# A change to a kernel

A Trainium2 kernel in raw Bass. Each change is traced through the code before it is run; then its result is given, and at the end why.

## The inputs

From the reference program:

~~~python
D_MODEL = 1024
BATCH = 1
SEQ = 256
DEPTH = 2
MEM_LEN = 256
HEAD_DIM = 64
EPS = 1e-6
A_WIDTH = D_MODEL // 2
A_HEADS = A_WIDTH // HEAD_DIM
MOBA_BLOCK = 256
MOBA_TOPK = 3
MOBA_QCHUNK = 64
B_HEADS = 4
B_VW = D_MODEL // 4
B_DV = B_VW // B_HEADS
B_DK = B_DV // 2
B_KW = B_HEADS * B_DK
GATE_RANK = 16
GATE_TEMP = 16.0
GLA_CHUNK = 64
M_WIDTH = D_MODEL // 4
M_HEADS = 4
M_DH = M_WIDTH // M_HEADS
IN_SPLITS = (A_WIDTH, A_WIDTH, A_WIDTH, A_WIDTH,
             B_KW, B_KW, B_VW, B_VW, GATE_RANK,
             M_WIDTH, M_WIDTH)
IN_PROJ = sum(IN_SPLITS)
DEPTH_2 = 1
HG_HEADS = 8
HG_KDIM = 128
HG_VDIM = 128
HG_CHUNK = 64
HG_WIDTH_K = HG_HEADS * HG_KDIM
HG_WIDTH_V = HG_HEADS * HG_VDIM
MLA_HEADS = 8
MLA_Q_RANK = 384
MLA_KV_RANK = 256
MLA_NOPE = 128
MLA_ROPE = 64
MLA_VDIM = 128
MLA_QK_DIM = MLA_NOPE + MLA_ROPE
ROPE_THETA = 10000.0
Q_BLOCK = 128
N_BRANCH = 2
IN_COLS = sum(IN_SPLITS_2)
N_GROUPS = 8
EXPERTS_PER_GROUP = 8
TOP_K_IN_GROUP = 2
EXPERT_FF = 512
def setup_inputs(seed=0):
    out = dict(first_inputs(seed))
    for name, value in second_inputs(seed + 1).items():
        if name != "x":
            out[name + "_2"] = value
    return out
def setup_inputs(seed=0):
    import zlib
    import numpy as np
    out = dict(_drawn_inputs(seed))
    spreads = {}
    factors = {'g_pre': 4.266,
     'g_q_moba': 3.509,
     'g_k_moba': 7.122,
     'g_gla_out': 5.162,
     'g_mem': 8.0,
     'g_q_mem': 8.0,
     'g_k_mem': 7.326,
     'attn_norm_w_2': 3.013,
     'hg_out_norm_w_2': 21.8,
     'mla_q_norm_w_2': 8.0,
     'mla_kv_norm_w_2': 8.0,
     'router_group_b_2': 32.232,
     'router_expert_b_2': 46.352,
     'final_norm_w_2': 8.084,
     'hg_lower_bound_2': 4.0,
     'ffn_norm_w_2': 8.0,
     'router_group_w_2': 4.666,
     'router_expert_w_2': 4.92,
     'expert_w1_2': 4.604,
     'expert_w3_2': 4.298,
     'expert_w2_2': 4.328}
    for name, (base, spread) in spreads.items():
        noise = np.random.default_rng([zlib.crc32(name.encode()), seed]).standard_normal(out[name].shape)
        drawn = base * np.exp(spread * noise) if base else spread * noise
        out[name] = __import__('jax').numpy.asarray(drawn.astype(out[name].dtype))
    for name, factor in factors.items():
        out[name] = (out[name] * factor).astype(out[name].dtype)
    return out
~~~

## The kernel

This version passes the check below. Parts that the changes do not touch are left out, as marked.

~~~python
from collections import deque
from contextlib import ExitStack, nullcontext
import concourse.bass as bass
from concourse import mybir
F32 = mybir.dt.float32
I32 = mybir.dt.int32
F32R = mybir.dt.float32r
ALU = mybir.AluOpType
ACTF = mybir.ActivationFunctionType
AXX = mybir.AxisListType.X
D = 1024
NE = 64
# ... lines 13 to 26 left out
for _n, _w in [("U", 512), ("UX", 256), ("MB", 128), ("Dm", 384), ("CM", 384), ("HM", 4), ("invf", 32),
               ("ident", 128), ("Lt", 128), ("ones", 128), ("places", 32), ("seats", 32), ("tie", 64), ("S4", 32), ("eps", 1), ("one", 1)]:
    CS[_n] = (_at, _at + _w)
    _at += _w
NCS, MIXERS = _at, CS["ident"][0]
EXP_LN = "natural_log_exp_and_others"
SILU = "silu_and_others"
SIGMOID = "sigmoid_and_others"
TABLES = {ACTF.Exp: EXP_LN, ACTF.Ln: EXP_LN, ACTF.Silu: SILU, ACTF.Sin: SILU, ACTF.Sigmoid: SIGMOID}
# ... lines 36 to 42 stand in the diff
NRW = 6
GROUPS = ((0, 512), (2, 256), (3, 256))
def regions():
    for lev, blk in LEV:
        for a in range(0, 128, blk):
            yield lev, a, a + blk // 2, blk // 2
# ... lines 49 to 56 left out
    def mark(self, sem, *names):
        n = self.count[sem.name] = self.count.get(sem.name, 0) + 1
        self.newest = (sem, n)
        for k in names:
            if self.dry:
                assert k not in self.value, k
                self.value[k] = (sem, n)
            else:
                assert self.value[k] == (sem, n), k
        return sem
# ... lines 67 to 70 left out
    def at(self, *name):
        return (None, 0) if self.dry else self.value[name]
# ... lines 73 to 79 left out
    def wait_ge(self, sem, value):
        if sem is not None and self.met.get(sem.name, 0) < value:
            self.met[sem.name] = value
            self.e.wait_ge(sem, value)
class Nothing:
    def then_inc(self, sem, by):
        return self
# ... lines 87 to 96 left out
    def __init__(self, pool, only=None):
        self.pool, self.only, self.value = pool, only, None
# ... lines 99 to 104 left out
class Job:
    def __init__(self, engine, length, step, after, behind, takes, gives, spare, table, rank, n):
        self.engine, self.length, self.step, self.takes, self.gives = engine, length, step, takes, gives
        self.spare, self.table, self.rank, self.n = spare, table, rank, n
        self.after, self.behind, self.then, self.follow, self.left = after, behind, [], [], 0
        self.started = self.ended = None
class Plan:
    BEHIND = {"PE": 200, "ACT": 140, "DVE": 115, "SP": 3000}
    def __init__(self):
        self.jobs, self.order = [], {"PE": [], "ACT": [], "DVE": [], "SP": []}
        self.free = {"bank": deque((b, 0) for b in range(8)), "sq": deque(("sq", i, 0) for i in range(2)),
# ... lines 116 to 152 left out
    def run(self):
# ... lines 154 to 160 left out
        busy, table = dict.fromkeys(self.order, 0), [None]
# ... lines 162 to 208 left out
def streams(A):
    def rows(w):
# ... lines 211 to 235 left out
def order_of_work(uses):
    P = Plan()
    P.pieces, P.ends, P.final, P.scores = [], {}, {}, {}
    parts = []
    for u, (kind, _, k, n, _) in enumerate(uses):
# ... lines 241 to 250 left out
    done, hi, lo, used, cursor = {}, [], [], [], [0]
    def pe(length, *step, **more):
        return P.job("PE", length, *step, **more)
    def act(length, *step, **more):
        return P.job("ACT", length, *step, **more)
    def dve(length, *step, **more):
        return P.job("DVE", length, *step, **more)
    def a(n):
        return 55 + 0.84 * n
    def v(n):
        return 60 + 1.07 * n
# ... lines 262 to 265 left out
    TURN, TINY, TINY_ACT, GAP = 109, 195, 240, 60
    def bank(only=None):
        return Place("bank", only)
# ... lines 269 to 312 left out
    def piece(lhs, k, jobs, first, final, after=(), takes=(), spare=0):
# ... lines 314 to 320 left out
        P.final[lhs] = p
        return used[-1]
    def mult(lhs, jobs, ready):
        bs = banks(1 + max(j[3] for j in jobs))
        at = [(t, c0, n, bs[b], o) for t, c0, n, b, o in jobs]
        for k in range(8):
            one = piece(lhs, k, at, k == 0, k == 7, after=[done["T", ready, k // 2 * 2]], takes=bs if k == 0 else (), spare=1)
        return bs, one
    def turn(n, k2, *after, hi=()):
        B = bank()
# ... lines 331 to 338 left out
    def stats(n, *after):
        G = Place("row")
        after = {0: [load("x"), loads["x1"]], "mem": [load("mem")]}.get(n, []) + list(after)
# ... lines 342 to 344 left out
        done["rstd", n] = dve(5 * TINY, "stats end", n, after=[three], gives=[G])
    def heads(l, what, bs, final):
        n = 256 if what in ("qm", "mk") else 512
        rows = "mem" if what == "mk" else l
        sq, nt = [Place("sq"), Place("sq")], [Place("nt"), Place("nt")]
        more = 2 * a(256) if n == 256 else 0
        one = act(more + 2 * a(n), "heads sq", l, what, bs, sq, after=[final, done["rstd", rows] if more else None], takes=sq,
                  table=SILU if what == "qm" else None)
        G = Place("heads")
        two = dve(2 * v(n) + 2 * TINY, "heads sum", l, what, sq, after=[one, done["rstd", rows]], takes=[G], gives=sq)
        three = act(2 * TINY_ACT, "heads root", l, what, after=[two], table=EXP_LN)
        four = dve(4 * TINY + 2 * v(n), "heads norm", l, what, bs, nt, after=[three], takes=nt, gives=[G, *bs])
        for t in range(2):
            B = bank()
            five = pe(n // 128 * TURN + GAP, "turn k", l, what, t, nt[t], B, after=[four], takes=[B], gives=[nt[t]])
            done[what, l, t] = act(a(n), "turn k", l, what, t, nt[t], B, after=[five], gives=[B])
        return one
    def attention(at, n, after):
        kind = at[0]
# ... lines 364 to 366 left out
        for i in range(n):
            if i % 2 == 0:
                pair = banks(2)
                scores = pe({"mem": 4 * 216, "moba": 2 * 330, "mla": 2 * 650 + 660}[kind] + GAP, "score pair", at, i, *pair,
# ... lines 371 to 373 left out
            if kind == "mem":
                one = dve(v(512), "scores", at, i, B, after=[scores])
                two = act(2 * a(256) + 300, "exp", at, i, after=[one, turned[i - nP] if i >= nP else None], gives=[B],
                          table=EXP_LN)
            else:
                one = dve(v(384) + v(128) + v(256), "scores", at, i, B, after=[scores, exps[i - 2] if i >= 2 else None],
                          gives=[B])
                two = act(a(128) + a(256) + 350, "exp", at, i, after=[one, turned[i - nP] if i >= nP else None], table=EXP_LN)
            exps.append(two)
            C = bank()
            three = pe(wide // 128 * TURN + GAP, "turn p", at, i, C, after=[two], takes=[C])
            turned.append(three)
            four = act(a(wide), "turn p", at, i, C, after=[three, valued[i - 2] if i >= 2 else None], gives=[C])
            O = bank()
            five = pe((4 if kind == "mem" else 3) * 220 + GAP, "values", at, i, O, after=[four, *after(-1)], takes=[O])
# ... lines 389 to 391 left out
    def gla(l):
        kept = []
        for t in range(2):
            DX, B, E, K, P0, P1, O = bank(), bank(), Place("E"), Place("K"), bank(), bank(), bank()
            Q = [Place("Q") for _ in range(4)]
            sq, G = Place("sq"), Place("gla")
            one = pe(2 * r(512) + 2 * r(128) + GAP, "gla decay", l, t, DX, B, after=[done["lf", l], done["kb", l], done["matrices"], *kept], takes=[DX, B], spare=1)
            two = act(a(512) + 2 * a(128), "gla exp", l, t, DX, B, E, after=[one, done.get(("kx", l))], takes=[E], gives=[B, DX],
                      table=EXP_LN)
            three = dve(3 * v(512) + v(128 if t == 0 else 512), "gla scale", l, t, E, K, Q,
                        after=[two, done["kb", l]], takes=[K, Q[0], Q[1]])
            done["kx" if t == 0 else "qx", l] = three
            four = pe(f(512) + 250 + GAP, "gla near", l, t, P0, P1, E, K, Q, after=[three], takes=[P0, P1], gives=[Q[0], Q[1]],
# ... lines 405 to 412 left out
            else:
                CX = bank()
                nine = pe(f(512) + GAP, "gla cross", l, CX, after=[three], takes=[CX])
                more = [act(a(512), "gla cross", l, CX, after=[nine], gives=[CX])]
            ten = pe((4 if t == 0 else 8) * 200 + GAP, "gla out", l, t, O, after=[eight, done["vb", l], *more], takes=[O])
            eleven = act(a(256), "gla sq", l, t, O, sq, after=[ten], takes=[sq])
            twelve = dve(v(256) + TINY, "gla sum", l, t, sq, after=[eleven], takes=[G], gives=[sq])
            thirteen = act(2 * TINY_ACT, "gla root", l, t, after=[twelve], table=EXP_LN)
            done["ob", l, t] = dve(4 * TINY + 2 * v(256), "gla norm", l, t, O, after=[thirteen, done["gb", l], done["rstd", "mem"]],
                                   gives=[O, G])
# ... lines 423 to 433 stand in the diff
                three = act(3 * 430, "decay log", l, sq, after=[two], table=EXP_LN)
                done["lf", l] = dve(3 * v(256), "decay end", l, sq, after=[three], gives=sq)
            elif q == "qkv":
                bs, final = mult(("h", l), [(None, 0, 128, 0, 0), (None, 128, 128, 0, 256), (0, 256, 256, 1, 0),
                                            (1, 256, 256, 1, 256)], l)
                done["vb", l] = act(2 * a(256), "qkv out", l, bs, after=[final, done["rstd", l]], gives=[bs[1]])
                done["kb", l] = dve(v(256) + v(1024), "qkv out", l, bs, after=[final], gives=[bs[0]])
# ... lines 441 to 447 left out
            elif q in ("q", "k", "qm"):
                bs, final = mult(("h", l), PAIR, l)
                first = heads(l, q, bs, final)
                if q == "qm":
                    if l == 0:
                        i = dve(4 * TINY, "sine", 1, after=[P.turns])
                        done["rope"] = act(a(64), "sine", 1, after=[i, first], table=SILU)
                    def there(i, l=l):
                        return [done["qm", l, t] for t in range(2)] + [done["mk", l, t] for t in range(2)] + done["moba", l]
                    done["mem att", l] = attention(("mem", l), 4, there)
                    turn(("o", l), 6, *done["mem att", l])
            elif q in ("ga", "va"):
                bs, final = mult(("h", l), PAIR, l)
                done[q, l] = act(2 * a(512) + (200 if q == "ga" else 0), q + " out", l, bs, after=[final, done["rstd", l]], gives=bs,
                                 table=SILU if q == "ga" else None)
                if l == 0 and q == "ga":
                    i = dve(4 * TINY, "sine", 0, after=[P.turns])
                    i = act(a(64), "sine", 0, after=[i, done["ga", 0]], table=SILU)
# ... lines 466 to 480 left out
        for k0 in (0, 2):
            one = dve(v(512), "gate a", l, k0, after=[done["ga", l], *done["moba", l][2 * k0:2 * k0 + 4]])
            turn(("o", l), k0, one)
        bs = [banks(2) for _ in range(2)]
# ... lines 485 to 501 left out
    two = act(a(1024), "bounds", after=[one], table=SIGMOID)
    bounds = dve(v(1024), "bounds end", after=[two])
    mixers = len(P.jobs)
    def group(half):
        bs, final = mult(("h", 2), PAIR, 2)
        sq, nt = [Place("sq"), Place("sq")], [Place("nt"), Place("nt")]
        one = act(2 * a(580), "f out", half, bs, sq, after=[final, done["rstd", 2]], takes=sq, gives=bs, table=SIGMOID)
        for t in range(2):
            done["fg", half, t] = two = dve(3 * v(512), "forget", half, t, sq[t], nt[t], after=[one, bounds], takes=[nt[t]])
            three = act(2 * a(512), "forget log", half, t, sq[t], after=[two], table=EXP_LN)
# ... lines 512 to 515 left out
        bs, final = mult(("h", 2), PAIR, 2)
        done["v", half] = act(2 * a(512), "i out", half, bs, after=[final, done["rstd", 2]], gives=bs)
        bs, final = mult(("h", 2), [(None, i * 128, 128, i // 2, i % 2 * 256) for i in range(4)], 2)
# ... lines 519 to 521 left out
        bs, final = mult(("h", 2), [(0, 0, n, 0, 0), (1, 0, n, 1, 0)], 2)
# ... lines 523 to 537 left out
    def up_projections():
        rows = [done["fg", g, t] for g in range(2) for t in range(2)]
# ... lines 540 to 606 left out
    B = bank()
# ... lines 608 to 617 left out
    before = P.jobs[mixers:]
    barrier = [P.job(e, 0, "end", "mixers", after=before, rank=9) for e in ("PE", "ACT", "DVE")]
    for half in range(2):
        bs, final = mult(("h", 2), PAIR, 2)
# ... lines 622 to 626 left out
    for name in ("sa", "sb"):
        for half in range(2):
            bs, final = mult(("h", 2), PAIR, 2)
            done[name, half] = act(2 * a(580), "gate out", name, half, bs, after=[final, *barrier], gives=bs, table=SIGMOID)
    h_free = used[-1]
    for half in range(2):
        bs, final = mult(("oa",), PAIR, "oa")
        done["ya", half] = dve(2 * v(512), "branch a", half, bs, after=[final, done["sa", half], *barrier], gives=bs)
    table = act(1, "table", after=[done["sb", 1]], table=EXP_LN)
# ... lines 636 to 643 left out
        bs, final = mult(("om",), PAIR, "om")
# ... lines 645 to 651 left out
        bs, final = mult(("y",), jobs, "y")
# ... lines 653 to 659 left out
    P.logits = bank(5)
    logits = []
    def late(c, k0, n):
        B = [bank() for _ in range(2 if c == 3 else n // 2)]
        one = pe(2 * n * TURN + GAP, "turn x", c, k0, n, B, after=[done["new x", 2, c], used[P.final["om",]]], takes=B)
# ... lines 665 to 669 left out
        logits.append(pe(4 * n * 111 + GAP, "logits", k0, n, P.logits, after=two, takes=[P.logits] if k0 == 0 else [],
# ... lines 671 to 681 left out
    act(2 * TINY_ACT, "mean x", after=[P.jobs[-1]], table=EXP_LN, rank=1)
    parts_x(3, 256)
    before = list(P.jobs)
# ... lines 685 to 687 left out
    P.run()
# ... lines 689 to 691 left out
def program(nc, A, out, cap=CAP):
    with ExitStack() as ctx:
# ... lines 694 to 703 left out
        def mem(kb, cols):
            a = int(kb * 256)
            return arena[:, a:a + cols]
        banks = [ctx.enter_context(nc.psum_tensor(f"ps{i}", [128, 512], F32)) for i in range(8)]
        def ps(B):
            return banks[B[0]]
# ... lines 710 to 722 left out
        pk = mem(136 + MIXERS / 256, NPK)
        late = mem(136 + (MIXERS + NPK) / 256, NCS - MIXERS)
        small = mem(148, 256)
        assert MIXERS + PK["gffn"][0] >= 2048 and NCS + NPK <= 10.75 * 256
        sqb = [mem(196 + 2 * i, 512) for i in range(2)]
        ntb = [mem(201 + 2 * i, 512) for i in range(2)]
# ... lines 729 to 734 stand in the diff
        spread, diag = mem(181, 256), mem(182, 256).rearrange("p (t c) -> p t c", t=2)
        memx = mem(72, 2048).rearrange("p (t d) -> p t d", t=2)
        mTr = rounded("mT_hi", 64, 8, 256), rounded("mT_lo", 96, 8, 256)
        mkT_ = [mem(a, 512).rearrange("p (j s) -> p j s", j=2) for a in (72, 64)]
        mv_ = [mem(a, 512).rearrange("p (t c) -> p t c", t=2) for a in (74, 66)]
        ga = mem(76, 1024).rearrange("p (t c) -> p t c", t=2)
        kbT = mem(80, 256)
        wgu = mem(81, 256)
        rbT = mem(82, 256)
        lfr = rounded("lfb_hi", 83, 2, 128), rounded("lfb_lo", 82, 2, 128)
        vb = mem(84, 512).rearrange("p (t c) -> p t c", t=2)
        gb = mem(86, 512).rearrange("p (t c) -> p t c", t=2)
# ... lines 747 to 805 left out
        SS = {n: sm(2) for n in (0, "mem", 1, 2, "cq", "ckv")}
        EV = {n: sm(2) for n in (0, "mem", 1, 2)}
        R2 = {n: sm(2) for n in (0, "mem", 1, 2)}
        SS["qm"], SS["mk"], SS["q"], SS["k"] = sm(8), sm(8), sm(16), sm(16)
# ... lines 810 to 826 left out
        ident = c("ident")
        assert CS["U"] == (0, 512) and CS["UX"] == (512, 768)
        UU = rounded("U_hi", 136, 1, 768)
        s_cst, s_mem, s_id, s_pk = sem("s_cst"), sem("s_ml"), sem("s_id"), sem("s_pk")
# ... lines 831 to 836 left out
        pe_mult, pe_turn, pe_full, pe_prob, pe_lin = (sem(n) for n in ("pe_mult", "pe_turn", "pe_full", "pe_prob", "pe_lin"))
        pe_moe, pe_x = sem("pe_moe"), sem("pe_x")
        act_hi, act_turned, act_out, act_norm, act_prob, act_lin = (
            sem(n) for n in ("act_hi", "act_turned", "act_out", "act_norm", "act_prob", "act_lin"))
        act_moe = sem("act_moe")
        dve_lo, dve_turned, dve_out, dve_norm, dve_prob, dve_lin = (
            sem(n) for n in ("dve_lo", "dve_turned", "dve_out", "dve_norm", "dve_prob", "dve_lin"))
# ... lines 844 to 850 left out
        mark, at, ever = book.mark, book.at, book.ever
# ... lines 852 to 931 left out
        HEADWISE = {"qm": (4, 256), "mk": (4, 256), "q": (8, 512), "k": (8, 512)}
# ... lines 933 to 946 left out
        def tensor(e):
            w = Waits(e)
            def room(B):
                b, n = B
                w.wait_ge(*ever("outA", b, n - 1))
                w.wait_ge(*ever("outV", b, n - 1))
            def turns(B, src, n, names):
                for j in range(n):
                    i = e.transpose(ps(B)[:, j * 128:j * 128 + 128], src[:, j * 128:j * 128 + 128], ident)
                i.then_inc(mark(pe_turn, ("in", *B), *names), 1)
            for kind, *s in plan.order["PE"]:
                if kind == "mult":
# ... lines 959 to 963 left out
                    for j, (t, c0, n, B, o) in enumerate(jobs):
                        if first and o == 0:
                            room(B)
# ... lines 967 to 978 left out
                elif kind == "turn":
                    n, k2, B = s
                    src = turned(n, k2)[0]
                    w.wait_ge(s_id, 16)
# ... lines 983 to 998 left out
                        w.wait_ge(*at("fin", ("mem", n[1]), 3))
                    else:
                        w.wait_ge(*at("gated", n[1], k2))
                    room(B)
                    for k in range(2):
                        for t in range(2):
# ... lines 1005 to 1010 stand in the diff
                    w.wait_ge(s_gu[l], 16)
                    room(B)
                    for t in range(2):
                        i = e.matmul(ps(B)[:, t * 128:t * 128 + 128], rbT[0:16, t * 128:t * 128 + 128],
                                     wgu[0:16, l * 128:l * 128 + 128], start=True, stop=True)
                    i.then_inc(mark(pe_full, ("in", *B)), 1)
                elif kind == "turn k":
                    l, what, t, nt, B = s
                    w.wait_ge(*at("normed", what, l, t))
                    room(B)
                    turns(B, ntb[nt[1]], HEADWISE[what][1] // 128, [("F", *nt)])
                elif kind == "score pair":
                    a, i, *bs = s
                    j = i // 2
                    rows = slice(0, 64), slice(64, 128)
                    if a[0] == "mem":
                        for what in ("qm", "mk"):
                            w.wait_ge(*at("qkT", what, a[1], 0))
                            w.wait_ge(*at("qkT", what, a[1], 1))
                        room(bs[0])
                        room(bs[1])
                        for t in range(2):
                            for r, B in zip(rows, bs):
# ... lines 1034 to 1037 left out
                    elif a[0] == "moba":
# ... lines 1039 to 1041 left out
                        room(bs[0])
                        room(bs[1])
                        for r, B in zip(rows, bs):
                            e.matmul(ps(B)[:, 0:128], qT[r, j, 0:128], kT1[r, j, 0:128], start=True, stop=True)
                        for r, B in zip(rows, bs):
                            e.matmul(ps(B)[:, 128:384], qT[r, j, 128:256], kT1[r, j, 0:256], start=True, stop=True).then_inc(
                                mark(pe_prob, ("in", *B)), 1)
                    else:
# ... lines 1050 to 1055 left out
                        for h, B in zip((i, i + 1), bs):
                            room(B)
# ... lines 1058 to 1061 left out
                        for r, B in zip(rows, bs):
                            e.matmul(ps(B)[:, 0:128], qpT[r, j, 0:128], kpT[r, 0:128], start=False, stop=True,
                                     skip_group_check=True)
                        for r, B in zip(rows, bs):
                            e.matmul(ps(B)[:, 128:384], qpT[r, j, 128:256], kpT[r, 0:256], start=False, stop=True,
                                     skip_group_check=True).then_inc(mark(pe_prob, ("in", *B)), 1)
                elif kind == "turn p":
# ... lines 1069 to 1071 left out
                    room(B)
                    turns(B, P, P.shape[1] // 128, [("pt", a, i)])
                elif kind == "values":
# ... lines 1075 to 1080 left out
                    room(B)
# ... lines 1082 to 1265 left out
                elif kind == "turn x":
# ... lines 1267 to 1270 left out
                    for t in range(2):
                        w.wait_ge(*at("new x", 2, c_, t))
                        for k in range(n):
# ... lines 1274 to 1276 left out
                            if t and k % each == each - 1:
                                i.then_inc(mark(pe_turn, ("in", *B)), 1)
# ... lines 1279 to 1403 left out
            for ex in range(NE - 1):
# ... lines 1405 to 1411 left out
                if ex == 9:
                    w.wait_ge(*at("mxr"))
                    w.wait_ge(*at("hid", ex - 1))
                    e.transpose(B6[0:1, 0:128], mxr, ident).then_inc(mark(pe_moe, ("worst",)), 1)
# ... lines 1416 to 1486 left out
        def scalar(e):
            w = Waits(e)
            table = [None]
            def use(want):
                if want != table[0]:
                    table[0] = want
                    e.preload_act_table_set(want)
            def run(o, i, f, scale=1.0, **more):
                if f in TABLES:
                    use(TABLES[f])
                return e.activation(o, i, f, scale=scale, **more)
            def copy(o, i, scale=1.0):
                return e.activation(o, i, ACTF.Copy, scale=scale)
# ... lines 1500 to 1502 left out
            def root(what, width, *key):
# ... lines 1504 to 1506 left out
                run(r0, ms, ACTF.Ln).then_inc(mark(act_norm), 1)
                w.wait_ge(*book.newest)
                run(r0, r0, ACTF.Exp, scale=-0.5).then_inc(mark(act_norm, ("r0", *key)), 1)
            def squared(B, sq, heads, dim, *key):
# ... lines 1511 to 1516 left out
                run(o, i, ACTF.Square).then_inc(mark(act_norm, ("squared", *key)), 1)
            use(EXP_LN)
            for kind, *s in plan.order["ACT"]:
                if kind == "stats sum":
                    n, = s
                    if n in (0, "mem"):
                        for arrived in (s_x if n == 0 else [s_mem]):
                            w.wait_ge(arrived, 16)
                        run(oG[:, 0, :], (x if n == 0 else memx)[:, 0, :], ACTF.Square, accum_out=SS[n][:, 0:1]).then_inc(
# ... lines 1526 to 1528 left out
                elif kind == "turn":
# ... lines 1530 to 1542 left out
                    else:
                        copy(hi[:, 0, :], i[:, 0, :], scale=gain[:, 0:1])
                        o = copy(hi[:, 1, :], i[:, 1, :], scale=gain[:, 1:2])
                    o.then_inc(mark(act_turned, ("Thi", n, k2)), 1)
                elif kind == "split":
# ... lines 1548 to 1560 left out
                    (hi, _), src = parts_of(q), columns(u, kp, half, n)
                    if uses[u][0] == "fold":
                        hi = in_runs(hi, n // 128)
                    o = copy(hi, src, scale=p(gain)[:, kp:kp + 1] if gain else 1.0)
                    o.then_inc(mark(act_hi, ("hi", q)), 1)
                elif kind == "gb out":
# ... lines 1567 to 1576 stand in the diff
                    use(EXP_LN)
                    w.wait_ge(s_cst, 48)
                    w.wait_ge(*at("z", l))
                    w.wait_ge(*ever("F", *sq[1][0:2], sq[1][2] - 1))
                    run(az, z, ACTF.Abs).then_inc(mark(act_norm), 1)
                    w.wait_ge(*book.newest)
                    run(az, az, ACTF.Exp, scale=-1.0).then_inc(mark(act_norm), 1)
                    w.wait_ge(*book.newest)
                    run(az, az, ACTF.Ln, bias=c("one")).then_inc(mark(act_norm, ("az", l)), 1)
                elif kind == "qkv out":
# ... lines 1587 to 1589 left out
                    for t in range(2):
                        o = copy(vb[:, t, :], ps(bs[1])[:, t * 256:t * 256 + 256], scale=R2[l][:, t:t + 1])
                    o.then_inc(mark(act_out, ("vb", l), ("outA", *bs[1])), 1)
                elif kind == "heads sq":
                    l, what, bs, sq = s
                    heads, n = HEADWISE[what]
                    if what == "mk":
                        w.wait_ge(*at("rstd", "row", "mem"))
                        for t in range(2):
                            w.wait_ge(*at("in", *bs[t]))
                            copy(mv_[l][:, t, :], ps(bs[t])[:, 256:512], scale=SS["mem"][:, t:t + 1]).then_inc(
                                mark(act_out, ("V", "mem", l, t)), 1)
                    if what == "qm":
                        use(SILU)
                        w.wait_ge(*at("rstd", "row", l))
                        for t in range(2):
                            w.wait_ge(*at("in", *bs[t]))
                            run(gm[:, t, :], ps(bs[t])[:, 256:512], ACTF.Silu, scale=SS[l][:, t:t + 1]).then_inc(
                                mark(act_out, ("gm", l, t)), 1)
                    for t in range(2):
                        squared(bs[t], sq[t], heads, 64, what, l, t)
                        book.also("outA", *bs[t])
# ... lines 1612 to 1614 left out
                elif kind == "ga out":
                    l, bs = s
                    use(SILU)
                    for t in range(2):
                        w.wait_ge(*at("in", *bs[t]))
                        run(ga[:, t, :], ps(bs[t])[:, :], ACTF.Silu, scale=SS[l][:, t:t + 1]).then_inc(
                            mark(act_out, ("ga", l, t), ("outA", *bs[t])), 1)
                elif kind == "va out":
                    l, bs = s
                    w.wait_ge(*at("rstd", "row", l))
                    for t in range(2):
                        w.wait_ge(*at("in", *bs[t]))
                        copy(va[:, t, :], ps(bs[t])[:, :], scale=SS[l][:, t:t + 1]).then_inc(
                            mark(act_out, ("V", "moba", l, t), ("outA", *bs[t])), 1)
                elif kind == "turn k":
                    l, what, t, nt, B = s
                    dst, gain = {"qm": (qmT, f"gqm{l}"), "mk": (mkT_[l], f"gkm{l}"), "q": (qT, f"gqa{l}"),
# ... lines 1632 to 1635 left out
                    copy(dst[:, :, t * 128:t * 128 + 128], ps(B)[:, 0:n * 128].rearrange("p (j s) -> p j s", j=n),
                         scale=g8[what, l] if (what, l) in g8 else p(gain)).then_inc(mark(act_turned, ("qkT", what, l, t), ("outA", *B)), 1)
                elif kind == "exp":
# ... lines 1639 to 1651 left out
                    src = ps(B) if a[0] == "mem" else place(a, i, "S")[0]
                    for j, (t, c0, m) in enumerate(SEGS[a[0]]):
                        o = run(P[:, c0:c0 + m], src[:, c0:c0 + m], ACTF.Exp, bias=nm[:, j:j + 1], accum_out=su[:, j:j + 1])
                    o.then_inc(mark(act_prob, ("exp", a, i), *([("outA", *B)] if a[0] == "mem" else [])), 1)
                elif kind == "turn p":
# ... lines 1657 to 1661 left out
                    copy(T, ps(B)[:, 0:T.shape[1]]).then_inc(mark(act_prob, ("pc", a, i), ("outA", *B)), 1)
                elif kind in ("gla exp", "hg exp"):
                    if kind == "gla exp":
                        l, t, DX, B, E = s
                        scale = 1.0 / 16.0
                    else:
                        g, t, h4, B, E = s
                        scale = 1.0
# ... lines 1670 to 1674 left out
                    run(o[:, 512:640], ps(B)[:, 0:128], ACTF.Exp, scale=-scale).then_inc(
                        mark(act_lin, ("e", *E), ("outA", *B)), 1)
                    if kind == "gla exp":
# ... lines 1678 to 1680 left out
                        run(EXb, ps(DX)[:, 0:128], ACTF.Exp, scale=scale).then_inc(
                            mark(act_lin, ("ex", l, t), ("outA", *DX)), 1)
                elif kind == "hg ex":
# ... lines 1684 to 1690 left out
                    run(scr[3], ps(DX)[:, :], ACTF.Exp).then_inc(mark(act_lin, ("ex2", g, t), ("outA", *DX)), 1)
                elif kind in ("gla collect", "hg collect"):
# ... lines 1693 to 1701 left out
                    o.then_inc(mark(act_lin, far, ("outA", *P1)), 1)
                elif kind == "gla cross":
                    l, CX = s
                    w.wait_ge(*at("in", *CX))
                    copy(attb[2], ps(CX)[:, :]).then_inc(mark(act_lin, ("ax", l), ("outA", *CX)), 1)
                elif kind == "hg cross":
# ... lines 1708 to 1710 left out
                    copy(scr[2], ps(CX)[:, :]).then_inc(mark(act_lin, ("ax2", g), ("outA", *CX)), 1)
# ... lines 1712 to 1723 left out
                elif kind == "sine":
# ... lines 1725 to 1727 left out
                    run((sinT, cosT)[i], rt[:, 128:192], ACTF.Sin).then_inc(mark(act_out, ("rope", i)), 1)
# ... lines 1729 to 1741 left out
                elif kind == "turn x":
                    k, B = s
                    w.wait_ge(*at("in", *B))
                    copy(hT[:, k, :], ps(B)[:, 0:256], scale=p("gffn")[:, k:k + 1]).then_inc(
# ... lines 1746 to 1748 left out
                elif kind == "bounds":
                    w.wait_ge(*at("lb", "gap"))
                    run(lb[:, 0, :], lb[:, 0, :], ACTF.Sigmoid).then_inc(mark(act_out, ("lb", 0)), 1)
                elif kind == "f out":
                    half, bs, sq = s
                    use(SIGMOID)
                    w.wait_ge(*at("rstd", "row", 2))
                    for t in range(2):
# ... lines 1757 to 1759 left out
                        run(sqb[sq[t][1]], ps(bs[t])[:, :], ACTF.Sigmoid, scale=SS[2][:, t:t + 1]).then_inc(
                            mark(act_out, ("f", half, t), ("outA", *bs[t])), 1)
                elif kind == "forget log":
# ... lines 1763 to 1765 left out
                    run(sqb[sq[1]], sqb[sq[1]], ACTF.Ln).then_inc(mark(act_out), 1)
                    w.wait_ge(*book.newest)
                    copy(logs(half, t, slice(0, 512))[0], sqb[sq[1]]).then_inc(mark(act_out, ("lf2 hi", half, t)), 1)
                elif kind == "spread":
                    B, = s
                    w.wait_ge(*at("in", *B))
                    copy(spread, ps(B)[:, 0:256]).then_inc(mark(act_out, ("spread",), ("outA", *B)), 1)
# ... lines 1773 to 1778 left out
                elif kind == "i out":
                    half, bs = s
                    w.wait_ge(*at("r2", 2))
                    for t in range(2):
                        w.wait_ge(*at("in", *bs[t]))
                        copy(v[:, t, half * 512:half * 512 + 512], ps(bs[t])[:, :], scale=R2[2][:, t:t + 1]).then_inc(
                            mark(act_out, ("v", half, t), ("outA", *bs[t])), 1)
                elif kind == "hq silu":
# ... lines 1787 to 1792 left out
                    i.then_inc(mark(act_out, ("hq", half)), 1)
                elif kind == "c sq":
                    what, bs, sq = s
                    n = 384 if what == "cq" else 256
                    for t in range(2):
# ... lines 1798 to 1800 left out
                        run(sqb[sq[t][1]][:, 0:n], ps(bs[t])[:, 0:n], ACTF.Square, accum_out=SS[what][:, t:t + 1]).then_inc(
# ... lines 1802 to 1810 left out
                elif kind == "qn":
# ... lines 1812 to 1815 left out
                    copy(qnT[:, half * 4 + h:half * 4 + h + 2, :].rearrange("p h s -> p (h s)"), ps(B)[:, :],
                         scale=192.0 ** -0.5).then_inc(mark(act_out, ("qn", half * 4 + h), ("outA", *B)), 1)
                elif kind == "turn qp":
                    half, t, nt, B = s
                    w.wait_ge(*at("in", *B))
                    copy(qpT[:, half * 2:half * 2 + 2, t * 128:t * 128 + 128],
                         ps(B)[:, 0:256].rearrange("p (j s) -> p j s", j=2), scale=192.0 ** -0.5).then_inc(
# ... lines 1823 to 1835 left out
                elif kind == "hg gate":
                    half, bs, sq = s
                    use(SILU)
                    for t in range(2):
                        w.wait_ge(*ever("F", *sq[t][0:2], sq[t][2] - 1))
                        w.wait_ge(*at("in", *bs[t]))
                        run(sqb[sq[t][1]], ps(bs[t])[:, :], ACTF.Silu, scale=SS[2][:, t:t + 1]).then_inc(
                            mark(act_out, ("hg silu", half, t), ("outA", *bs[t])), 1)
                elif kind == "gate out":
# ... lines 1845 to 1847 left out
                    for t in range(2):
                        w.wait_ge(*at("in", *bs[t]))
                        run((sa if name == "sa" else sb_)[:, t, half * 512:half * 512 + 512], ps(bs[t])[:, :],
                            ACTF.Sigmoid, scale=SS[2][:, t:t + 1]).then_inc(mark(act_out, (name, t, half), ("outA", *bs[t])), 1)
# ... lines 1852 to 1855 left out
            w.wait_ge(*at("rstd", "row", 3))
# ... lines 1857 to 1862 left out
            run(gx, gx, ACTF.Exp).then_inc(mark(act_moe, ("gx exp",)), 1)
            w.wait_ge(*at("es"))
            run(es, es, ACTF.Exp).then_inc(mark(act_moe, ("es exp",)), 1)
# ... lines 1866 to 1869 left out
            for ex in range(NE):
# ... lines 1871 to 1878 left out
                run(sil[ex % 2], B6[:, 0:128], ACTF.Silu).then_inc(mark(act_moe, ("sil", ex)), 1)
# ... lines 1880 to 1889 left out
            def end_root(t):
                ms, r0 = (o[:, t:t + 1] for o in guess["late"])
                w.wait_ge(*at("ms", "end", t))
                run(r0, ms, ACTF.Ln).then_inc(mark(act_norm), 1)
                w.wait_ge(*book.newest)
                run(r0, r0, ACTF.Exp, scale=-0.5).then_inc(mark(act_norm, ("r0", "end", t)), 1)
# ... lines 1896 to 1901 left out
            for t in range(2):
                w.wait_ge(*at("rstd", "end", t))
                w.wait_ge(*at("weighed", t))
                copy(done_[:, t, 0:512], weighed[:, t, :], scale=SS["end"][:, t:t + 1]).then_inc(mark(act_out, ("out", t, 0)), 1)
            w.wait_ge(*at("flag"))
            over = e.value_load(flagi[0:1, 0:1])
            with e.If(over > 0):
                w.wait_ge(*at("out", 1, 1))
                e.preload_act_table_set(SILU)
                for n in range(2 * NE):
# ... lines 1912 to 1915 left out
                    e.activation(H1s, B4[:, :], ACTF.Silu, scale=SS[3][:, n % 2:n % 2 + 1]).then_inc(fa_silu, 1)
                e.preload_act_table_set(EXP_LN)
                w.wait_ge(fv_sum, 4 * NE)
                for t in range(2):
                    e.activation(mem(188 + 4 * t, 1024), x[:, t, :], ACTF.Square, accum_out=SS["end"][:, t:t + 1]).then_inc(fa_norm, 1)
                ms, r0 = guess["late"]
                w.wait_ge(fv_norm, 1)
                e.activation(r0, ms, ACTF.Ln).then_inc(fa_norm, 1)
                w.wait_ge(fa_norm, 3)
                e.activation(r0, r0, ACTF.Exp, scale=-0.5).then_inc(fa_norm, 1)
            e.end_ifs()
        def vector(e):
            w = Waits(e)
            def copy(o, i):
                return e.tensor_copy(o, i)
# ... lines 1931 to 1954 left out
            def rsqrt(what, ss, *key):
# ... lines 1956 to 1963 left out
                tt(ss, ss, r0, ALU.mult).then_inc(mark(dve_norm, ("rstd", *key)), 1)
# ... lines 1965 to 2001 left out
            for kind, *s in plan.order["DVE"]:
# ... lines 2003 to 2033 left out
                elif kind == "turn":
# ... lines 2035 to 2044 left out
                    o.then_inc(mark(dve_turned, ("T", n, k2), ("outV", *B)), 1)
                elif kind == "split":
                    q, = s
                    u, kp, n, part = plan.pieces[q]
                    hi, lo = parts_of(q)
                    w.wait_ge(*at("hi", q))
                    src, gain = columns(u, kp, part, n), uses[u][4]
                    if uses[u][0] == "fold":
                        o = tt(in_runs(lo, n // 128), src, in_runs(hi.bitcast(F32), n // 128), ALU.subtract)
                    elif gain:
                        o = stt(lo, src, p(gain)[:, kp:kp + 1], hi.bitcast(F32), ALU.mult, ALU.subtract)
# ... lines 2056 to 2065 stand in the diff
                    w.wait_ge(*at("in", *B))
                    for q in sq:
                        w.wait_ge(*ever("F", *q[0:2], q[2] - 1))
                    w.wait_ge(*at("rstd", "row", l))
                    for t in range(2):
                        o = stt(z[:, t * 128:t * 128 + 128], ps(B)[:, t * 128:t * 128 + 128], SS[l][:, t:t + 1], p(f"bz{l}"),
                                ALU.mult, ALU.add)
                    o.then_inc(mark(dve_out, ("z", l), ("outV", *B)), 1)
# ... lines 2074 to 2084 left out
                elif kind == "qkv out":
# ... lines 2086 to 2089 left out
                    stt(qh, bc(ps(bs[0])[:, 0:256], 1, 4), 32.0 ** -0.5, bc(c("HM"), 2, 256), ALU.mult, ALU.mult).then_inc(
                        mark(dve_out, ("qb", l), ("outV", *bs[0])), 1)
                elif kind == "heads sum":
                    l, what, sq = s
                    n, rows = HEADWISE[what][0], "mem" if what == "mk" else l
# ... lines 2095 to 2097 left out
                    w.wait_ge(*at("ev", rows))
                    mean("heads", ss, 64, what, l, eps=EV[rows])
                elif kind == "heads norm":
# ... lines 2101 to 2104 left out
                    for t in range(2):
                        w.wait_ge(*at("outA", *bs[t]))
                        w.wait_ge(*ever("F", *nt[t][0:2], nt[t][2] - 1))
                        tt(heads_of(ntb[nt[t][1]][:, 0:width], n), heads_of(ps(bs[t])[:, 0:width], n),
                           bc(ss[:, t * n:t * n + n], 2, 64), ALU.mult).then_inc(
                            mark(dve_norm, ("normed", what, l, t), ("outV", *bs[t])), 1)
                elif kind == "scores":
# ... lines 2112 to 2122 left out
                    if a[0] != "mem":
# ... lines 2124 to 2130 left out
                        o.then_inc(mark(dve_prob, ("outV", *B)), 1)
                        w.wait_ge(*book.newest)
                    if a[0] == "mem":
                        total(nm, src[:, :].rearrange("p (t m) -> p t m", t=2), ALU.max, negate=True).then_inc(
                            mark(dve_prob, ("mx", a, i), ("outV", *B)), 1)
# ... lines 2136 to 2139 left out
                elif kind == "values":
# ... lines 2141 to 2156 left out
                    o.then_inc(mark(dve_prob, ("fin", a, i), ("outV", *B)), 1)
                elif kind == "gate a":
                    l, k0 = s
                    cs = slice(k0 * 128, k0 * 128 + 256)
                    w.wait_ge(*at("ga", l, 0))
                    w.wait_ge(*at("ga", l, 1))
                    w.wait_ge(*at("fin", ("moba", l), 2 * k0 + 3))
                    tt(oG[:, :, cs], oG[:, :, cs], ga[:, :, cs], ALU.mult).then_inc(mark(dve_prob, ("gated", l, k0)), 1)
# ... lines 2165 to 2200 left out
                elif kind in ("gla collect", "hg collect"):
# ... lines 2202 to 2206 left out
                    tt(att.rearrange("p (h i) -> p h i", h=4), ps(P0)[:, :].rearrange("p (h i) -> p h i", h=4),
                       bc(c("MB"), 1, 4), ALU.mult).then_inc(mark(dve_lin, near, ("outV", *P0)), 1)
# ... lines 2209 to 2212 left out
                elif kind == "gla norm":
# ... lines 2214 to 2216 left out
                    w.wait_ge(*at("outA", *O))
# ... lines 2218 to 2220 left out
                    w.wait_ge(*at("gb", l))
                    tt(o, o, gb[:, t, :], ALU.mult).then_inc(mark(dve_lin, ("ob", l, t)), 1)
# ... lines 2223 to 2226 left out
                elif kind == "hg norm":
# ... lines 2228 to 2230 left out
                    w.wait_ge(*at("outA", *O))
                    tt(heads_of(oG[:, t, g * 512:g * 512 + 512], 4), heads_of(ps(O)[:, :], 4), bc(ss, 2, 128),
                       ALU.mult).then_inc(mark(dve_lin, ("og", g, t), ("outV", *O)), 1)
# ... lines 2234 to 2303 left out
                elif kind == "turn x":
                    k0, n, B = s
                    w.wait_ge(*at("in", *B))
                    tt(hT[:, k0:k0 + n, :], ps(B)[:, 0:256 * n].rearrange("p (k s) -> p k s", k=n), bc(p("gffn")[:, k0:k0 + n], 2, 256),
                       ALU.mult).then_inc(mark(dve_turned, *[("T", 3, k0 + k) for k in range(n)], ("outV", *B)), 1)
# ... lines 2309 to 2347 left out
                elif kind == "spread":
                    w.wait_ge(*at("rstd", "row", 2))
# ... lines 2350 to 2366 left out
                elif kind == "c norm":
# ... lines 2368 to 2370 left out
                    for t in range(2):
                        w.wait_ge(*at("outA", *bs[t]))
# ... lines 2373 to 2379 left out
                            rotate(heads_of(ps(bs[t])[:, 256:320], 1), heads_of(kr[:, 0:64], 1), 1, t, ("outV", *bs[t]),
                                   factor=SS[2][:, t:t + 1])
                            w.wait_ge(*book.newest)
                            copy(kr[:, 64:128], kr[:, 0:64]).then_inc(mark(dve_out, ("nckv", t)), 1)
                elif kind == "turn cq":
                    t, nt, B = s
                    w.wait_ge(*at("in", *B))
                    tt(cqT[:, :, t * 128:t * 128 + 128], ps(B)[:, 0:384].rearrange("p (k s) -> p k s", k=3),
                       bc(p("gcq"), 2, 128), ALU.mult).then_inc(mark(dve_turned, ("cq", t), ("outV", *B)), 1)
                elif kind == "turn ckv":
                    t, nt, B = s
                    w.wait_ge(*at("in", *B))
                    tt(ckvT[:, :, t * 128:t * 128 + 128], ps(B)[:, 0:256].rearrange("p (k s) -> p k s", k=2),
                       bc(p("gckv"), 2, 128), ALU.mult).then_inc(mark(dve_turned, ("ckv", t), ("outV", *B)), 1)
# ... lines 2394 to 2415 left out
                elif kind == "branch b":
                    half, bs = s
                    cs = slice(half * 512, half * 512 + 512)
                    for t in range(2):
                        w.wait_ge(*at("in", *bs[t]))
                        w.wait_ge(*at("sb", t, half))
                        tt(sb_[:, t, cs], sb_[:, t, cs], ps(bs[t])[:, :], ALU.mult).then_inc(mark(dve_out, ("outV", *bs[t])), 1)
# ... lines 2423 to 2435 left out
            stt(SS[3], SS[3], 1.5, r0, ALU.add, ALU.mult).then_inc(mark(dve_norm, ("rstd", "row", 3)), 1)
# ... lines 2437 to 2587 left out
            def end_rsqrt(t):
# ... lines 2589 to 2595 left out
                tt(ss, ss, r0, ALU.mult).then_inc(mark(dve_norm, ("rstd", "end", t)), 1)
# ... lines 2597 to 2653 left out
        def sync(e):
# ... lines 2655 to 2688 left out
            e.dma_start(late[:, 0:128], A["cst"][:, MIXERS:MIXERS + 128]).then_inc(s_id, 16)
# ... lines 2690 to 2747 left out
        for engine in (tensor, scalar, vector, sync):
# ... lines 2749 to 2834 left out
~~~

## The check

Each version is built for the chip and then run in the instruction-level simulator with its race detector on. The run must end, and the outputs must be finite and agree with the reference within bounds. A version can fail by a data race, a semaphore race, a deadlock, NaN or inf, wrong values, a read of memory that it has not written, or a refusal by the build. The simulator fills memory that was never written with NaN and refuses most reads of bytes that still belong to an earlier tile. The race detector takes semaphore waits and drains, with what follows from them, as order. Queue order serves between TensorE's matmuls and transposes, except in the row-tile case below; on another engine it does not order a compute instruction's write after an earlier compute instruction's read, whatever the distance. It also counts as data races, when nothing orders them, two engines on one PSUM bank and 32-partition quadrant, reads included; two matmuls from different row tiles of one tiling mode into one bank and quadrant; and two Pool instructions in which different Q7 cores both read or both write the same 16 partitions, the cores being counted from each operand's start partition. A wait on an engine's compute instruction covers its earlier compute instructions. Most reads of SBUF or PSUM bytes last written under another tensor's name are refused, padding included.

## Change 1, to the kernel above

~~~diff
--- before.py
+++ after.py
@@ -36,7 +36,7 @@
 LEV = [(1, 32), (2, 64), (3, 128)]
 ORDER = (("gb", "qkv", "mem0", "mem1", "q", "k", "va", "ga", "qm"),
          ("gb", "qkv", "q", "k", "va", "ga", "qm"))
-COLS = {"gb": (2560, 2944), "qkv": (2048, 2560), "qm": (2832, 3344), "ga": (1536, 2048),
+COLS = {"gb": (2560, 2832), "qkv": (2048, 2560), "qm": (2832, 3344), "ga": (1536, 2048),
         "q": (0, 512), "k": (512, 1024), "va": (1024, 1536)}
 PLANES = (0, 1, 2, 3, 4, 5, 6, 7)
 BY_TURN = ((4, 5), (0, 1), (2, 3), (6, 7))
@@ -423,11 +423,14 @@
     def layer(l):
         for q in ORDER[l]:
             if q == "gb":
-                bs, final = mult(("h", l), [(0, 0, 256, 0, 0), (1, 0, 256, 0, 256), (None, 256, 128, 1, 0)], l)
+                bs, final = mult(("h", l), [(0, 0, 272, 0, 0), (1, 0, 272, 1, 0)], l)
                 if l == 0:
                     stats(0, used[2])
-                done["gb", l] = act(2 * a(256), "gb out", l, bs, after=[final, done["rstd", l]], gives=[bs[0]], table=SILU)
-                rb = dve(v(256), "gb out", l, bs, after=[final], gives=[bs[1]])
+                rb = dve(2 * v(16), "rb out", l, bs, after=[final])
+                done["gb", l] = act(2 * a(256), "gb out", l, bs, after=[final, rb, done["rstd", l]], gives=bs, table=SILU)
+                B = bank()
+                rb = pe(2 * 70 + GAP, "turn rb", l, B, after=[rb], takes=[B])
+                rb = dve(v(256), "turn rb", l, B, after=[rb], gives=[B])
                 B, sq = bank(), [Place("sq"), Place("sq")]
                 one = pe(4 * 160, "decay", l, B, sq, after=[rb], takes=[B, *sq])
                 two = dve(2 * v(128), "decay", l, B, sq, after=[one, done["rstd", l]], gives=[B])
@@ -729,6 +732,7 @@
         scr = [mem(184 + 2 * i, 512) for i in range(6)]
         asm = mem(205.25, 32)
         squares = mem(205.5, 6)
+        rbs = mem(205.625, 32).rearrange("p (t c) -> p t c", t=2)
         rope = mem(200, 256)
         cosT, sinT = rope[:, 0:64], rope[:, 64:128]
         rt = mem(149, 256)
@@ -1005,6 +1009,14 @@
                             i = e.transpose(ps(B)[:, k * 256 + t * 128:k * 256 + t * 128 + 128],
                                             src[:, t, (k2 + k) * 128:(k2 + k) * 128 + 128], ident)
                     i.then_inc(mark(pe_turn, ("in", *B)), 1)
+                elif kind == "turn rb":
+                    l, B = s
+                    w.wait_ge(s_id, 16)
+                    w.wait_ge(*at("rb rows", l))
+                    room(B)
+                    for t in range(2):
+                        i = e.transpose(ps(B)[0:16, t * 128:t * 128 + 128], rbs[:, t, :], ident)
+                    i.then_inc(mark(pe_turn, ("in", *B)), 1)
                 elif kind == "decay":
                     l, B, _ = s
                     w.wait_ge(*at("rb", l))
@@ -1567,10 +1579,11 @@
                     l, bs = s
                     use(SILU)
                     w.wait_ge(*at("rstd", "row", l))
-                    w.wait_ge(*at("in", *bs[0]))
-                    for t in range(2):
-                        o = run(gb[:, t, :], ps(bs[0])[:, t * 256:t * 256 + 256], ACTF.Silu, scale=SS[l][:, t:t + 1])
-                    o.then_inc(mark(act_out, ("gb", l), ("outA", *bs[0])), 1)
+                    for t in range(2):
+                        w.wait_ge(*at("rb rows", l))
+                        w.wait_ge(*at("in", *bs[t]))
+                        o = run(gb[:, t, :], ps(bs[t])[:, 0:256], ACTF.Silu, scale=SS[l][:, t:t + 1])
+                    o.then_inc(mark(act_out, ("gb", l), ("outA", *bs[0]), ("outA", *bs[1])), 1)
                 elif kind == "decay log":
                     l, sq = s
                     z, az = sqb[sq[0][1]][:, 0:256], sqb[sq[1][1]][:, 0:256]
@@ -2056,10 +2069,16 @@
                     else:
                         o = tt(lo, src, hi.bitcast(F32), ALU.subtract)
                     o.then_inc(mark(dve_lo, ("lo", q)), 1)
-                elif kind == "gb out":
+                elif kind == "rb out":
                     l, bs = s
-                    w.wait_ge(*at("in", *bs[1]))
-                    copy(rbT[0:16, :], ps(bs[1])[0:16, 0:256]).then_inc(mark(dve_out, ("rb", l), ("outV", *bs[1])), 1)
+                    for t in range(2):
+                        w.wait_ge(*at("in", *bs[t]))
+                        o = copy(rbs[:, t, :], ps(bs[t])[:, 256:272])
+                    o.then_inc(mark(dve_out, ("rb rows", l), ("outV", *bs[0]), ("outV", *bs[1])), 1)
+                elif kind == "turn rb":
+                    l, B = s
+                    w.wait_ge(*at("in", *B))
+                    copy(rbT[0:16, :], ps(B)[0:16, 0:256]).then_inc(mark(dve_out, ("rb", l), ("outV", *B)), 1)
                 elif kind == "decay":
                     l, B, sq = s
                     z = sqb[sq[0][1]][:, 0:256]
~~~

### Trace

1. The hunks, in order.
- `COLS["gb"]` shrinks from 384 to 272 columns, (2560, 2832).
- Plan: `mult` now has two jobs of width 272, one per bank (`bs[0]`, `bs[1]`, offset 0). New jobs are DVE "rb out", PE "turn rb" (takes a new bank `B`) and DVE "turn rb" (gives `B`). ACT "gb out" follows `rb` and gives both banks.
- New SBUF view `rbs = mem(205.625, 32)`, shape [128, 2, 16].
- PE "turn rb": waits on `s_id`, `("rb rows", l)` and `room(B)`, makes two transposes into `ps(B)[0:16, ...]`, marks `pe_turn`.
- ACT "gb out": reads `ps(bs[t])[:, 0:256]`, waits on "rb rows" and `("in", bs[t])`, marks outA for both banks.
- DVE "rb out" copies `ps(bs[t])[:, 256:272]` into `rbs`. DVE "turn rb" copies `ps(B)[0:16, 0:256]` into `rbT`.

2. Columns. The splits give 4×512 = 2048, then qb 2048–2176, kb 2176–2304, vb 2304–2560, gb 2560–2816, rank 2816–2832, qm from 2832. The range (2560, 2832) is gb plus the 16 rank columns, so local columns 256:272 are the rank part. An output of 272 fp32 is 1088 bytes, inside a 2 KiB bank. The old transposed job computed 128 rows, of which `[0:16, 0:256]` was kept. The new route yields the same 16×256 values, unscaled, and "decay" still applies `SS[l][:, t:t + 1]` afterwards. The arithmetic agrees.

3. Does the weight path accept a width of 272? The "split" step has `in_runs(hi, n // 128)`, with 272 // 128 = 2. That branch is under `uses[u][0] == "fold"`. The lines that set the kind and the width of each use (211–235, 241–250) are left out. Whether the float32r matmul takes 272 moving columns, the Trainium skill does not say; its page "TensorE: Matmul & The Clock Gate" gives 512 as the maximum, which 272 respects.

4. Placement of `rbs`. `a = int(kb * 256)` gives 52640, so it covers columns 52640–52672, bytes 210560–210688. The neighbours are `ntb[1] = mem(203, 512)` at 51968–52480, `asm` at 52544–52576 and `squares` at 52608–52614. None overlaps. The end lies at 205.75 KiB. The arena's declared width (694–703) is left out, as are any views placed above 205.5. The largest printed end before the change is column 52614. The `mem` views are slices of `arena`, so they carry one tensor name.

5. Who writes `rbs` before it is read? "rb out" writes `rbs[:, 0, :]` and `rbs[:, 1, :]`, all 128 partitions and 32 columns, and marks "rb rows" on the second copy, which covers the first. PE waits with `w.wait_ge(*at("rb rows", l))` before both transposes. In layer 1 "rb out" rewrites `rbs`, which PE read in layer 0. DVE has already waited `at("in", *B)` in layer 0's "turn rb", marked on the last transpose, and layer 1's projection depends on layer 0's result, which needs `lf` and so that job. That wait closes the write-after-read.

6. Two engines on `bs[0]` and `bs[1]`. DVE now reads columns 256:272 and ACT columns 0:256 of the same banks and quadrants. The Trainium skill, "PSUM — Partial Sum Buffer", states that reads by two engines on one bank and quadrant collide even at disjoint columns. For t = 0, ACT executes `w.wait_ge(*at("rb rows", l))` before its first `run`, and that mark follows both DVE copies. For t = 1 the wait is already met. No overlap remains between ACT and DVE.

7. DVE against PE on the same banks. "rb out" waits `at("in", *bs[t])` before each copy. At t = 0 PE may still write `bs[1]`, a different bank. The marking lines of "mult" (967–978) are left out. The job shape here, one job per bank at offset 0, equals `[(0, 0, n, 0, 0), (1, 0, n, 1, 0)]` in `compressed`, and `if first and o == 0: room(B)` fires once for each of the two banks.

8. Release of `bs`. `room` waits on both `ever("outA", b, n - 1)` and `ever("outV", b, n - 1)`. "rb out" marks outV and "gb out" marks outA for both banks, each name once, so `assert k not in self.value` holds. The planner gives the banks at "gb out", the later reader. The next PE writer therefore waits on jobs that were placed before it, and no cycle forms.

9. The transposes. The input `rbs[:, t, :]` is [128, 16] fp32 in SBUF, the output [16, 128] fp32 in PSUM at columns 0:128 and 128:256, starting at partition 0, with the 128×128 `ident` guarded by `s_id`. The contraction runs over all 128 partitions, so both instructions share one row tile and queue order serves. Each overwrites its own columns and nothing accumulates, so a clearing of written-bits by the second leaves the first's data intact. The DVE copy reads exactly partitions 0:16 and columns 0:256, all written.

10. The write to `rbT`. `rbT = mem(82, 256)` shares bytes with `lfb_lo` at 82 KiB. In layer 1 this copy must follow PE's reads of `lfb_lo` in layer 0's "gla decay". The old copy was ordered through `("in", bs[1])` on a later PE instruction. The new copy waits `("in", *B)` on a transpose that itself waits for "rb rows", which follows the final piece of `mult`. A wait on a PE instruction covers its earlier ones, so the order is at least as late as before. PE "decay" still waits `at("rb", l)`, now marked in DVE "turn rb". Bank `B` has one reader, which marks outV.

11. Removed waits. ACT's `("in", bs[0])` reappears inside the loop. DVE's `("in", bs[1])` reappears in "rb out". `pe_turn` and `dve_out` keep a single incrementing engine each, and the counts come from `mark` in queue order.

12. Deadlock? ACT "gb out" waits on DVE "rb out", which waits only on PE. The plan lists each new wait: `after=[final, rb, done["rstd", l]]` for ACT, `after=[rb]` for both "turn rb" jobs. The job "rb out" does not need "stats end", so it cannot block the `rstd` chain for longer than `final` takes. The new schedule may reorder other jobs whose ordering lines are partly left out.

13. Weighing. No printed line shows a fault. The riskiest new access is the ACT read of `ps(bs[t])[:, 0:256]` beside the DVE read of columns 256:272, and `w.wait_ge(*at("rb rows", l))` closes it. The open points are the arena width, the handling of 272 columns in unprinted lines, and the shifted schedule. The forecast is a pass.

Verdict before the run: it passes the check (chance of passing: 77 in 100).

### Result

The version passed the check. It also gave the right result on a Trainium2 chip.

## Why change 1 passed

A near version failed with a data race:

~~~text
PsumBankConflict: PSUM bank conflict (core 0): Activation READ(ps2) and the earlier DVE READ(ps2) both use PSUM bank 2, partitions 0-31, and nothing orders them: the earlier instruction is DVE instruction #338 and engine Activation is only synchronized with DVE instructions through #333.
Prior Instruction I-15105 : DVE TensorCopy wait:S[pe_mult]>=107 out=[dt.float32@arena_set+52640:[[52736, 128], [1, 16]]] in=[dt.float32@ps2_set+256:[[512, 128], [1, 16]]] 
[cut]
~~~

From that version to this one:

~~~diff
--- before.py
+++ after.py
@@ -1581,4 +1581,5 @@
                     w.wait_ge(*at("rstd", "row", l))
                     for t in range(2):
+                        w.wait_ge(*at("rb rows", l))
                         w.wait_ge(*at("in", *bs[t]))
                         o = run(gb[:, t, :], ps(bs[t])[:, 0:256], ACTF.Silu, scale=SS[l][:, t:t + 1])
~~~

The change puts two readers on each bank of `bs`: DVE "rb out" copies `ps(bs[t])[:, 256:272]` and ACT "gb out" reads `ps(bs[t])[:, 0:256]`. The deciding rule comes from the Trainium skill, "PSUM — Partial Sum Buffer": two engines on one bank and 32-partition quadrant collide, read against read and at disjoint columns included. The message applies the same rule.

The line that keeps it right is `w.wait_ge(*at("rb rows", l))` in ACT's loop. The mark sits on the second DVE copy, so it covers both copies, and ACT touches neither bank before DVE has finished.

The near version lacks only this line. Its prior instruction, I-15105, is a DVE TensorCopy from `ps2_set+256`, 16 columns, into `arena_set+52640`. That is `rbs[:, 0, :]`, since 205.625 × 256 = 52640, so t = 0. The part of the message shown does not print the ACT instruction; it is likely the Silu of "gb out" on `bs[0]`. ACT's remaining waits were `("in", *bs[t])`, a PE mark, and "rstd", and they reached DVE only through #333, short of #338. The planner's `after=[final, rb, ...]` arranges queues and emitted no wait here. In the original kernel ACT read `bs[0]` and DVE read `bs[1]`, separate banks. No chip run of the near version is shown.

The trace in hindsight. Step 6 decided it, naming the shared banks and the wait that the near version lacks. 

Steps 3 and 4 left open the 272-column width and the arena's extent, both in left-out lines. The pass, with the right result on the chip, settles both. The near version's message prints an arena row of 52736 columns, above the end of `rbs` at 52672. Step 7 rested on the left-out marking lines of "mult" and a similar job shape. Steps 5 and 10 rested on the dependence of layer 1 on layer 0, partly unprinted. Step 12's doubt about the shifted schedule is settled for this schedule by the race detector's pass.

To carry over. When a change repacks matmul outputs so that ScalarE and VectorE read different columns of one PSUM bank and quadrant, check that one engine has a semaphore wait on the other's last read of that bank; a shared wait on the matmul does not order the two readers.
